# A change to a kernel

A Trainium2 kernel in raw Bass. Each change is traced through the code before it is run; then its result is given, and at the end why.

## The inputs

From the reference program:

~~~python
D_MODEL = 1024
BATCH = 1
SEQ = 512
DEPTH = 1
N_MEM = 256
D_MIX = D_MODEL
D_A = D_MIX // 4
D_B = D_MIX // 4
D_C = D_MIX // 2
H_A = 4
H_B = 4
H_C = 4
DH_A = D_A // H_A
DH_B = D_B // H_B
DH_C = D_C // H_C
CHUNK = 128
CONV_B = 31
CONV_C = 4
CONV_F = 3
N_XHEADS = 4
DH_X = D_MODEL // N_XHEADS
D_FF = ((8 * D_MODEL // 3 + 255) // 256) * 256
D_IN = 2 * D_A + 2 * D_B + 2 * D_C + 2 * H_C
RMS_EPS = 1e-6
LN_EPS = 1e-5
DEPTH_2 = 2
NSA_HEADS = 8
NSA_KV_GROUPS = 2
NSA_HPG = NSA_HEADS // NSA_KV_GROUPS
NSA_HEAD_DIM = 64
NSA_WIDTH = NSA_HEADS * NSA_HEAD_DIM
NSA_KV_WIDTH = NSA_KV_GROUPS * NSA_HEAD_DIM
NSA_N_KV = 6
CMP_BLOCK = 32
CMP_STRIDE = 16
SEL_BLOCK = 64
SEL_TOP_N = 16
WINDOW = 512
NSA_QBLOCK = 64
POOL_WINDOWS = (2, 4, 8, 16)
POOL_GROUPS = len(POOL_WINDOWS)
POOL_WIDTH = D_MODEL - NSA_WIDTH
POOL_GROUP_DIM = POOL_WIDTH // POOL_GROUPS
A_IN = NSA_WIDTH + NSA_N_KV * NSA_KV_WIDTH + 3 * NSA_HEADS + POOL_WIDTH
GLA_HEADS = 4
GLA_KEY_WIDTH = D_MODEL // 2
def setup_inputs(seed=0):
    out = dict(first_inputs(seed))
    for name, value in second_inputs(seed + 1).items():
        if name != "x":
            out[name + "_2"] = value
    return out
def setup_inputs(seed=0):
    import zlib
    import numpy as np
    out = dict(_drawn_inputs(seed))
    spreads = {}
    factors = {'b_igate': 64.0,
     'ln_a_g': 8.0,
     'ln_a_b': 8.0,
     'conv_b_b': 4.263,
     'gn_b_g': 8.0,
     'gn_b_b': 8.0,
     'conv_c_b': 3.972,
     'hn_c_g': 7.498,
     'skip_c': 8.0,
     'norm_x_g': 8.0,
     'norm_mem_g': 8.0,
     'norm_ffn_g': 4.052,
     'conv_f_b': 5.231,
     'a_cmp_pos_2': 7.066,
     'a_cmp_b1_2': 39.956,
     'c_gate_b_2': 5.258}
    for name, (base, spread) in spreads.items():
        noise = np.random.default_rng([zlib.crc32(name.encode()), seed]).standard_normal(out[name].shape)
        drawn = base * np.exp(spread * noise) if base else spread * noise
        out[name] = __import__('jax').numpy.asarray(drawn.astype(out[name].dtype))
    for name, factor in factors.items():
        out[name] = (out[name] * factor).astype(out[name].dtype)
    return out
~~~

## The kernel

This version passes the check below. Parts that the changes do not touch are left out, as marked.

~~~python
from contextlib import ExitStack
import numpy as np
import concourse.bass as bass
from concourse import mybir
F32 = mybir.dt.float32
F32R = mybir.dt.float32r
ACT = mybir.ActivationFunctionType
ALU = mybir.AluOpType
AX = mybir.AxisListType
P = 128
D = 1024
S = 512
MEM = 256
KC = D // P
TB = S // P
DFF = 2816
FC = DFF // P
HID = 4096
GROUPS = HID // P // KC
CONV_B, CONV_C, CONV_F = 31, 4, 3
RING = 4
TILE = KC * P
RMS_EPS, LN_EPS = 1e-6, 1e-5
ALPHA = 4.0 ** 0.25
N_CMP, CMP_BLOCK, CMP_STRIDE = 31, 32, 16
# ... lines 26 to 31 left out
START, END = {}, {}
_at = 0
for _name, _n in STAGES:
# ... lines 35 to 42 stand in the diff
          ("ln1_g", 16), ("ln1_b", 16), ("ln2_g", 16), ("ln2_b", 16),
          ("conv_b_w", 2 * CONV_B), ("conv_b_b", 2), ("gn_b_g", 2), ("gn_b_b", 2),
# ... lines 45 to 52 left out
def columns(table):
    at, out = 0, {}
# ... lines 55 to 65 left out
def weight_stream(i):
# ... lines 67 to 69 left out
    def add(w, cols, k0=0, kc=KC):
        tiles.append(tile_of(w, k0, kc, cols))
# ... lines 72 to 85 left out
    for half in range(2):
# ... lines 87 to 112 left out
    def mlp(layer):
        for g in range(GROUPS):
            for j in range(KC):
                add(i["mlp_w1_2"][layer], chunk(g * KC + j))
            for c in range(KC):
                add(i["mlp_w2_2"][layer], chunk(c), g * KC, KC)
# ... lines 119 to 122 left out
    for half in range(2):
# ... lines 124 to 134 left out
def pack(table, values):
    where, width = columns(table)
    out = np.zeros((P, width), np.float32)
    for name, (at, n) in where.items():
# ... lines 139 to 200 left out
def memory_map(nc):
    m = {}
    at = 16512
    def place(name, shape, dtype, offset):
        m[name] = nc.alloc_sbuf_tensor_at(name, [P] + shape, dtype, offset=offset, align_bytes=4)[:]
# ... lines 206 to 210 left out
    def fill(start, table):
        for name, shape in table:
            place(name, shape, F32, start)
            start += 4 * int(np.prod(shape))
        return start
# ... lines 216 to 230 left out
    place("small1", [columns(SMALL1)[1]], F32, small)
    place("small2", [columns(SMALL2)[1]], F32, small)
    arena = fill(at, [("sq", [2, S]), ("xt", [2, S]), ("rstd", [S]), ("mean", [S])])
# ... lines 234 to 239 stand in the diff
    fill(x, [("row_t", [S]), ("row_F", [S]), ("row_M", [S]), ("row_em", [S]), ("row_den", [S]),
             ("q_c", [S]), ("k_c", [S]), ("v_c", [TB, P]), ("w_c", [TB, S]), ("p_c", [TB, S])])
    place("mn_hi", [KC, MEM], F32R, y)
# ... lines 243 to 270 left out
class Program:
    def __init__(self, nc, ctx, dram):
        self.nc, self.ctx, self.dram = nc, ctx, dram
        self.m = memory_map(nc)
        self.acc = ctx.enter_context(nc.psum_tensor("acc", [P, RING, 512], F32))[:]
        self.misc = ctx.enter_context(nc.psum_tensor("misc", [P, 4, 512], F32))[:]
# ... lines 277 to 279 left out
    def sem(self, name):
        if name not in self.sems:
            self.sems[name] = self.ctx.enter_context(self.nc.semaphore(name))
        return self.sems[name]
    def view(self, name):
        for tensor, where in self.tables:
            if name in where:
                at, n = where[name]
                return tensor[:, at:at + n]
        raise KeyError(name)
    def col(self, name, c, rows=P):
        return self.view(name)[0:rows, c:c + 1]
class Own:
    def __init__(self, engine, sem, base=0):
        self.engine, self.sem, self.base, self.n = engine, sem, base, 0
    def mark(self, instruction):
        instruction.then_inc(self.sem, 1)
        self.n += 1
        return self.n
    def settle(self, n=None):
        self.engine.wait_ge(self.sem, self.base + (self.n if n is None else n))
    def link(self, instruction):
        self.mark(instruction)
        self.settle()
def blk(b, n=P):
    return slice(b * n, (b + 1) * n)
def bf(ap):
    return ap.bitcast(F32)
def tensor_program(pr, pe):
    nc, m, acc, misc, sem = pr.nc, pr.m, pr.acc, pr.misc, pr.sem
    mm, turn = nc.tensor.matmul, nc.tensor.transpose
    ident, ones = pr.view("ident"), pr.view("ones")
    x_hi, x_lo, y_hi, y_lo = m["x_hi"], m["x_lo"], m["y_hi"], m["y_lo"]
    def claim(t):
# ... lines 314 to 322 stand in the diff
            if ready:
                pe.wait_ge(sem(ready), first + k)
            mm(out, m["w_hi"][:, slot, k], hi[:, k, 0:n], start=k == 0, stop=False)
# ... lines 326 to 331 stand in the diff
        pe.wait_ge(sem("tile_out"), t0)
        for j in range(tiles):
            claim(t0 + j)
            w_hi, w_lo = (m[w][:, (t0 + j) % RING].rearrange("p k n -> p (k n)") for w in ("w_hi", "w_lo"))
            for b in range(blocks):
                per_bank = 512 // width
                first, final = b % per_bank == 0, b % per_bank == per_bank - 1
                out = acc[:, (t0 + b // per_bank) % RING, blk(b % per_bank, width)]
                for i in range(per):
                    k = j * per + i
                    mm(out, hi[:, k, blk(b)], w_hi[:, blk(i, width)], start=k == 0 and first, stop=False)
                    mm(out, hi[:, k, blk(b)], w_lo[:, blk(i, width)], start=False, stop=False)
                    last = mm(out, lo[:, k, blk(b)], w_hi[:, blk(i, width)], start=False,
# ... lines 345 to 370 stand in the diff
    ws = pr.view("wsT").rearrange("p (h t) -> p h t", h=4)
# ... lines 372 to 384 left out
        last = turn(misc[:, 3, blk(sb, 4)], m["z"][0:4, 0, blk(sb)], ident[0:4, 0:4])
# ... lines 386 to 389 left out
    def std_mean(i, src, avg, ready, count):
        pe.wait_ge(sem(ready), count)
# ... lines 392 to 407 left out
    for head in range(4):
# ... lines 409 to 416 left out
        for tb in range(TB):
            at = CONV_C - 1 + tb * P
# ... lines 419 to 453 left out
                pe.wait_ge(sem("tile_out"), END["xq"])
# ... lines 455 to 461 left out
    for head in range(4):
# ... lines 463 to 472 left out
        for e in range(2):
# ... lines 474 to 476 left out
            for mb in range(2):
                last = mm(acc[:, c % 4, :], m["mem_v"][:, mb, blk(c)], m["pt_x"][:, mb], start=mb == 0, stop=mb == 1)
            last.then_inc(sem("xa_o"), 1)
    pe.wait_ge(sem("xa_y"), KC)
# ... lines 481 to 488 stand in the diff
                  ready="glu_hidden" if c == 0 else None, first=8 * g + 1)
    with pe.Fori(0, 2) as g:
        glu_group(g, g * 24 + START["glu0"], 8)
# ... lines 492 to 497 left out
        last = turn(misc[:, 2, tb * 32:tb * 32 + 24], m["gate_f"][0:24, blk(tb)], ident[0:24, 0:24])
# ... lines 499 to 515 left out
    pe.wait_ge(sem("tile_out"), START["nsa_in"] + 11)
    for g in range(2):
        for tb in range(TB):
            for c in range(4):
                at = (tb * 4 + c) * 32
# ... lines 521 to 532 left out
    pe.wait_ge(sem("tile_out"), END["nsa_in"])
# ... lines 534 to 567 left out
    pe.wait_ge(sem("pool_r"), 4)
# ... lines 569 to 590 stand in the diff
    for head in range(4):
        mm(misc[:, head, :], gate_w2[0:16, head], m["a_g"][0:16], start=True, stop=True).then_inc(sem("gla_z"), 1)
    for half in range(2):
# ... lines 594 to 614 left out
    def gla_out(head):
# ... lines 616 to 619 left out
        for n in range(8):
            for e in range(2):
                at = e * 256 + n // 2 * 64
# ... lines 623 to 633 left out
    pe.wait_ge(sem("tile_out"), END["gla_in"])
    for head in range(4):
        gla_out(head)
        gla_sum(head)
# ... lines 638 to 647 stand in the diff
    z = m["z"]
    own = Own(act, sem("act_step"))
    def out(t, slot, dst, func=ACT.Copy, src=None, **more):
        act.wait_ge(sem("tile_done"), t + 1)
        f(dst, acc[:, slot] if src is None else src, func, **more).then_inc(sem("tile_out"), 1)
    def out_wide(t, last, dst, func=ACT.Copy, src=None):
        act.wait_ge(sem("tile_done"), last + 1)
        f(dst, acc[:, t % RING] if src is None else src, func).then_inc(sem("tile_out"), 1)
# ... lines 656 to 683 stand in the diff
    out(0, 0, z[0:4, 1], src=acc[32:36, 0])
# ... lines 685 to 701 left out
    own.link(f(fr, fr, ACT.Identity, bias=pr.col("b_fgate", 0, 4)))
    own.link(f(rt, fr, ACT.Abs))
    own.link(f(rt, rt, ACT.Exp, scale=-1.0))
    f(rt, rt, ACT.Ln, bias=1.0).then_inc(sem("row_ln"), 1)
# ... lines 706 to 712 left out
    for half in range(2):
# ... lines 714 to 723 left out
        f(m["sq"][:, i % 2], src, ACT.Square).then_inc(sem("std_sq"), 1)
# ... lines 725 to 737 left out
    for head in range(4):
        for x, dst in enumerate((m["q_c"], m["k_c"], m["v_c"])):
            act.wait_ge(sem("qkv"), 3 * head + x + 1)
            src = misc[:, x, :] if x < 2 else misc[:, x, :].rearrange("p (b n) -> p b n", b=TB)
            f(dst, src, ACT.Copy).then_inc(sem("qkv_out"), 1)
        for sb in range(TB):
            act.wait_ge(sem("gap"), 4 * head + sb + 1)
            w = m["w_c"][:, sb, sb * P:]
            f(w, w, ACT.Exp, scale=-1.0).then_inc(sem("w_exp"), 1)
        act.wait_ge(sem("cell_sum"), head + 1)
        f(m["cell"][:, head], misc[:, 2, :], ACT.Copy).then_inc(sem("cell_out"), 1)
    act.wait_ge(sem("den_added"), 4)
    f(m["row_den"][0:4], m["row_den"][0:4], ACT.Abs).then_inc(sem("den_abs"), 1)
    for i in range(2, 6):
        std(i, m["cell"][:, i - 2])
# ... lines 753 to 760 stand in the diff
    def x_exp(head):
# ... lines 762 to 768 left out
    for head in range(4):
        if head < 3:
            x_exp(head + 1)
# ... lines 772 to 780 stand in the diff
            act.wait_ge(sem("glu_conv"), g * 8 + (j + 1))
            out(t, slot, m["g_in"][:, j % 2, CONV_F - 1:])
            act.wait_ge(sem("glu_conv"), g * 8 + (j + 3))
            f(m["g_act"][:, j % 2], m["g_act"][:, j % 2], ACT.Gelu).then_inc(sem("glu_gelu"), 1)
            if j < 2:
                act.wait_ge(sem("glu_resid"), g * 8 + 2)
# ... lines 787 to 804 stand in the diff
        out(t0 + j, (t0 + j) % RING, dst)
    for i in range(2):
        out_wide(t0 + 5 + i, t0 + 6, m["v_br"].rearrange("p r b n -> p b r n")[:, 2 * i:2 * i + 2],
# ... lines 808 to 813 left out
    f(m["gate_t"], misc[:, 2, 0:P].rearrange("p (b n) -> p b n", b=TB)[:, :, 0:24], ACT.Copy).then_inc(sem("gate_t"), 1)
# ... lines 815 to 819 left out
    f(m["kc"][:, 0:N_CMP], misc[:, 3, 0:N_CMP], ACT.Copy).then_inc(sem("cmp_kv_out"), 1)
    act.wait_ge(sem("cmp_kv"), 2)
    f(m["vc"][0:N_CMP], misc[0:N_CMP, 2, 256:384], ACT.Copy).then_inc(sem("cmp_kv_out"), 1)
# ... lines 823 to 825 left out
        f(e, e, ACT.Exp, scale=0.125).then_inc(sem("cmp_exp"), 1)
# ... lines 827 to 840 left out
    for i in range(16):
# ... lines 842 to 844 left out
        for sb in range(TB):
# ... lines 846 to 848 left out
            f(m["pt_n"][:, sb, sb * P:], misc[:, sb, sb * P:], ACT.Copy).then_inc(sem("n_pt"), 1)
        if i < 15:
            n_exp(i + 1, 2)
            n_exp(i + 1, 3)
# ... lines 853 to 881 stand in the diff
        out(t0 + 1 + c, (t0 + 1 + c) % RING, m["q_g"][:, c])
# ... lines 883 to 885 left out
    for head in range(4):
# ... lines 887 to 891 left out
        own.link(f(gt, gt, ACT.Exp, scale=-1.0))
        f(gt, gt, ACT.Ln, bias=1.0).then_inc(sem("gla_ln"), 1)
        act.wait_ge(sem("gla_b"), head + 1)
        f(gz, gb, ACT.Exp, scale=1.0 / 16).then_inc(sem("gla_exp"), 1)
        f(gt, gb, ACT.Exp, scale=-1.0 / 16).then_inc(sem("gla_exp"), 1)
# ... lines 897 to 899 left out
        f(gz, gz, ACT.Exp, scale=1.0 / 16).then_inc(sem("gla_exp"), 1)
# ... lines 901 to 906 left out
    def gla_kd(head):
        act.wait_ge(sem("gla_turned"), head + 1)
        f(m["kd_tok"], misc[:, 3, :].rearrange("p (b n) -> p b n", b=TB), ACT.Copy).then_inc(sem("gla_kd"), 1)
    gla_kd(0)
    for head in range(4):
# ... lines 912 to 914 left out
        for odd in range(2):
# ... lines 916 to 918 left out
            f(chunks(m["sq"]), src, ACT.Square).then_inc(sem("gla_sq"), 1)
            f(chunks(m["o_g"]), src, ACT.Copy).then_inc(sem("gla_o_out"), 1)
        act.wait_ge(sem("gla_ss"), head + 1)
# ... lines 922 to 935 stand in the diff
    z, h, xt = m["z"], m["h"], m["xt"]
    own = Own(dve, sem("dve_step"))
# ... lines 938 to 961 stand in the diff
    dve.wait_ge(sem("small1_in"), 16)
    ws = pr.view("wsT").rearrange("p (h t) -> p h t", h=4)
    dve.wait_ge(sem("norm_ready"), 2 * KC)
# ... lines 965 to 972 left out
    dve.wait_ge(sem("tile_out"), 5)
    before = own.n
    for j in range(CONV_C):
        for c in range(4):
            if j:
                own.settle(before + 4 * (j - 1) + c + 1)
            step = conv_step(m["xconv"][:, c], m["xc"][:, c, j:j + S], pr.col("conv_c_w", 4 * j + c),
# ... lines 980 to 984 left out
    dve.wait_ge(sem("tile_out"), 9)
    for c in range(2):
        own.mark(v.tensor_tensor(m["b_in"][:, c, CONV_B - 1:], m["b_in"][:, c, CONV_B - 1:], z[:, 2 + c], ALU.mult))
    dve.wait_ge(sem("tile_out"), 15)
# ... lines 989 to 992 left out
        last = v.bn_aggr(m["v_mv"][:, tb], m["v_stats"][:, tb])
# ... lines 994 to 1011 left out
    before = own.n - TB
# ... lines 1013 to 1017 left out
        last = v.tensor_tensor(vt[:, tb], vt[:, tb], pr.view("ln_a_b"), ALU.add)
    last.then_inc(sem("v_a_ready"), 1)
    before = own.n
    for j in range(CONV_B):
        for c in range(2):
# ... lines 1023 to 1026 left out
            step = conv_step(m["conv_b"][:, c], m["b_in"][:, c, j:j + S], pr.col("conv_b_w", 2 * j + c),
# ... lines 1028 to 1036 left out
    def centre(i, src):
        dve.wait_ge(sem("std_mean"), i + 1)
        v.tensor_tensor(src, src, misc[:, i % 2, :], ALU.subtract).then_inc(sem("std_centred"), 1)
# ... lines 1040 to 1089 left out
    for i in range(2, 6):
        centre(i, m["cell"][:, i - 2])
        if i >= 4:
# ... lines 1093 to 1099 stand in the diff
        own.link(v.tensor_reduce(m["xa_max"][:, tb:tb + 1], misc[:, tb % 2, 0:MEM], AX.X, ALU.max))
        v.tensor_scalar(m["xa_neg"][:, tb:tb + 1], m["xa_max"][:, tb:tb + 1], -1.0 / 16, None, ALU.mult)\
# ... lines 1102 to 1112 left out
    for i in range(16):
        if i < 15:
            x_max((i + 1) // 4, (i + 1) % 4)
        x_norm(i // 4, i % 4)
# ... lines 1117 to 1123 stand in the diff
    dve.wait_ge(sem("norm_ready"), chunks_before("ffn") + KC)
    for b in range(2):
        v.memset(xt[:, b, 0:1], 0.0).then_inc(sem("glu_resid"), 1)
# ... lines 1127 to 1133 stand in the diff
            return view[:, j:j + 9][:, bass.ds(g * 8, 1)]
        for j in range(n):
            t = t0 + 2 * j
            slot = (START["glu0"] + 2 * j) % RING
            src, dst = m["g_in"][:, j % 2], m["g_act"][:, j % 2]
            dve.wait_ge(sem("tile_out"), t + 1)
            step.link(v.tensor_scalar(dst, src[:, 0:S], scalar(conv_w[:, 0], j), scalar(conv_bias, j),
                                      ALU.mult, ALU.add))
            step.link(v.scalar_tensor_tensor(dst, src[:, 1:S + 1], scalar(conv_w[:, 1], j), dst, ALU.mult, ALU.add))
            v.scalar_tensor_tensor(dst, src[:, 2:S + 2], scalar(conv_w[:, 2], j), dst, ALU.mult, ALU.add)\
                .then_inc(sem("glu_conv"), 1)
            dve.wait_ge(sem("glu_gelu"), g * 8 + (j + 1))
# ... lines 1146 to 1158 stand in the diff
    own.mark(v.memset(m["u_n"][:, :, 0:16], 0.0))
    for i in range(2):
        dve.wait_ge(sem("tile_out"), t0 + 2 + i)
        halves = m["k_cmp"][:, i].rearrange("p (b j) -> p b j", j=CMP_STRIDE)
        for half in range(2):
# ... lines 1164 to 1191 left out
    dve.wait_ge(sem("tile_out"), END["nsa_in"])
    inv = pr.view("pool_inv").rearrange("p (g t) -> p g t", g=4)
    for g in range(4):
# ... lines 1195 to 1197 left out
        src = u
        for step in range(g + 1):
            d = 2 ** step
            lo = 2 * d - 1
# ... lines 1202 to 1238 left out
            n_max(i + 1, 3)
    n_y(3)
# ... lines 1241 to 1278 stand in the diff
    for head in range(4):
        dve.wait_ge(sem("gla_ln"), head + 1)
        own.link(v.scalar_tensor_tensor(gz, gz, 0.0, gt, ALU.min, ALU.subtract))
        v.tensor_tensor_scan(gb, pr.view("keep"), gz, 0.0, ALU.mult, ALU.add).then_inc(sem("gla_b"), 1)
# ... lines 1283 to 1291 left out
    dve.wait_ge(sem("tile_out"), END["gla_in"])
# ... lines 1293 to 1305 left out
    for head in range(4):
# ... lines 1307 to 1310 left out
        for e in range(2):
            c = 2 * head + e
            x = xt[:, e]
# ... lines 1314 to 1323 stand in the diff
        pool.wait_ge(sem("weights_in%d" % slot), turn * 16)
        if not isinstance(t, int) or t >= RING:
            pool.wait_ge(sem("tile_done"), t - RING + 1)
        pool.sem_inc(sem("tile_claimed"), 1)
        hi = m["w_hi"][:, slot].rearrange("p k n -> p (k n)")
        nc.gpsimd.tensor_scalar(hi, m["raw"][:, slot], 1.0, 0.0, ALU.mult, ALU.add).then_inc(sem("weights_high"), 1)
        pool.wait_ge(sem("weights_high"), t + 1)
        nc.gpsimd.tensor_tensor(m["w_lo"][:, slot].rearrange("p k n -> p (k n)"), m["raw"][:, slot], bf(hi),
                                ALU.subtract).then_inc(sem("weights_split"), 1)
    for slot in range(RING):
        split(slot, slot, 1)
    with pool.Fori(1, N_TILES // RING) as r:
        for slot in range(RING):
            split(slot, r * RING + slot, r + 1)
    for slot in range(N_TILES % RING):
# ... lines 1339 to 1352 stand in the diff
            sp.dma_start(m["raw"][:, slot], stream[bass.ds(r, 1), slot].rearrange("a p n -> p (a n)"))\
                .then_inc(sem("weights_in%d" % slot), 16)
    for slot in range(N_TILES % RING):
# ... lines 1356 to 1361 stand in the diff
        block = ctx.enter_context(nc.Block())
# ... lines 1363 to 1377 left out
def kernel(**inputs):
# ... lines 1379 to 1387 left out
    dram = {name: nc.dram_tensor(name + "_dram", a.shape, F32, kind="ExternalInput").ap() for name, a in arrays.items()}
    dram["out"] = nc.dram_tensor("out_dram", (P, KC, S), F32, kind="ExternalOutput").ap()
# ... lines 1390 to 1393 left out
~~~

## The check

Each version is built for the chip and then run in the instruction-level simulator with its race detector on. The run must end, and the outputs must be finite and agree with the reference within bounds. A version can fail by a data race, a semaphore race, a deadlock, NaN or inf, wrong values, a read of memory that it has not written, or a refusal by the build. The simulator fills memory that was never written with NaN and refuses most reads of bytes that still belong to an earlier tile.

## Change 1, to the kernel above

~~~diff
--- before.py
+++ after.py
@@ -35,8 +35,9 @@
     START[_name], END[_name] = _at, _at + _n
     _at += _n
 N_TILES = _at
-NORMS = ["mem", "mix", "xat", "ffn", "fin", "ln1a", "ln2a", "ln1b", "ln2b"]
+NORMS = ["mix", "mem", "xat", "ffn", "fin", "ln1a", "ln2a", "ln1b", "ln2b"]
 LAYER_NORMS = NORMS[5:]
+HALF = KC // 2
 def chunks_before(name):
     return KC * NORMS.index(name)
 PARAMS = [("norm_mix_g", 8), ("norm_x_g", 8), ("norm_mem_g", 8), ("norm_ffn_g", 8), ("final_g", 8),
@@ -234,6 +235,7 @@
     end = nc.sbuf_usable_end
     a = fill(arena, [("mem_k", [KC, MEM]), ("mem_v", [2, D])])
     place("mem_in", [KC, MEM], F32, arena)
+    fill(a, [("sum_sq", [S]), ("sum_h", [S])])
     e = fill(a, [("xc", [4, S + CONV_C - 1]), ("xconv", [4, S]), ("b_in", [2, S + CONV_B - 1]), ("v_tok", [TB, 256]),
                  ("v_stats", [TB, 6]), ("v_mv", [TB, 2]), ("v_rstd", [TB]), ("g_col", [TB, 4])])
     assert e <= end, (e, end)
@@ -314,9 +316,7 @@
         pe.wait_ge(sem("weights_split"), t + 1)
         if not isinstance(t, int) or t >= RING:
             pe.wait_ge(sem("tile_out"), t - RING + 1)
-    def dense(t, slot, hi, lo, kc=KC, n=S, norm=None, ready=None, first=1):
-        if norm:
-            ready, first = "norm_ready", chunks_before(norm) + 1
+    def dense(t, slot, hi, lo, kc=KC, n=S, ready=None, first=1):
         claim(t)
         out = acc[:, slot, 0:n]
         for k in range(kc):
@@ -326,6 +326,19 @@
             mm(out, m["w_hi"][:, slot, k], lo[:, k, 0:n], start=False, stop=False)
             last = mm(out, m["w_lo"][:, slot, k], hi[:, k, 0:n], start=False, stop=k == kc - 1)
         last.then_inc(sem("tile_done"), 1)
+    def opening(t0, first_tile, norm):
+        slots = [(first_tile + j) % RING for j in range(3)]
+        for j in range(3):
+            claim(t0 + j)
+        for k in range(KC):
+            pe.wait_ge(sem("norm_ready"), chunks_before(norm) + k + 1)
+            for slot in slots:
+                out = acc[:, slot]
+                mm(out, m["w_hi"][:, slot, k], x_hi[:, k], start=k == 0, stop=False)
+                mm(out, m["w_hi"][:, slot, k], x_lo[:, k], start=False, stop=False)
+                last = mm(out, m["w_lo"][:, slot, k], x_hi[:, k], start=False, stop=k == KC - 1)
+                if k == KC - 1:
+                    last.then_inc(sem("tile_done"), 1)
     def tokens(t0, width, hi, lo, blocks):
         per = TILE // width
         tiles = KC // per
@@ -345,26 +358,29 @@
                               stop=k == KC - 1 and final)
             last.then_inc(sem("tile_done"), 1)
     def stage(name, hi, lo, n, at=0, width=S, norm=None, ready=None):
-        for i in range(n):
+        if norm:
+            opening(START[name], START[name], norm)
+        for i in range(3 if norm else 0, n):
             t = START[name] + at + i
-            dense(t, t % RING, hi, lo, n=width, norm=norm if i == 0 else None, ready=ready if i == 0 else None)
+            dense(t, t % RING, hi, lo, n=width, ready=ready if i == 0 else None)
     def sum_squares(name, n=S):
-        for k in range(KC):
-            pe.wait_ge(sem("norm_sq"), chunks_before(name) + k + 1)
-            mm(misc[:, 1, 0:n], ones, m["sq"][:, k % 2, 0:n], start=k == 0, stop=k == KC - 1)\
-                .then_inc(sem("norm_summed"), 1)
-    def sum_features(name, resid, first):
-        for k in range(KC):
-            pe.wait_ge(sem(resid), first + k)
-            last = mm(misc[:, 0, :], ones, m["h"][:, k], start=k == 0, stop=k == KC - 1)
-        last.then_inc(sem("ln_mean"), 1)
+        pe.wait_ge(sem("norm_added"), chunks_before(name) + KC)
+        mm(misc[:, 1, 0:n], ones, m["sum_sq"][:, 0:n], start=True, stop=True).then_inc(sem("norm_summed"), 1)
+    def sum_features(name, part):
+        i = LAYER_NORMS.index(name)
+        pe.wait_ge(sem("ln_sum"), 2 * i + part + 1)
+        if part:
+            pe.wait_ge(sem("ln_mean_out"), 3 * i + 1)
+        mm(misc[:, 0, :], ones, m["sum_h"], start=True, stop=True).then_inc(sem("ln_mean"), 1)
     pe.wait_ge(sem("const_in"), 16)
+    sum_squares("mix")
+    opening(0, 0, "mix")
+    pe.wait_ge(sem("norm_rstd"), 1)
     sum_squares("mem", MEM)
-    sum_squares("mix")
-    stage("mix_in", x_hi, x_lo, 13, norm="mix")
+    stage("mix_in", x_hi, x_lo, 10, at=3)
     tokens(13, 256, x_hi, x_lo, TB)
     stage("mix_in", x_hi, x_lo, 2, at=15)
-    pe.wait_ge(sem("norm_ready"), KC)
+    pe.wait_ge(sem("norm_ready"), chunks_before("mem") + KC)
     stage("mem_kv", m["mn_hi"], m["mn_lo"], 8, width=MEM)
     for half in range(2):
         tokens(START["mem_kv"] + 8 + 4 * half, 512, m["mn_hi"], m["mn_lo"], MEM // P)
@@ -481,8 +497,9 @@
     stage("xo", y_hi, y_lo, KC)
     sum_squares("ffn")
     def glu_group(g, t0, n):
-        for j in range(2 * n):
-            dense(t0 + j, (START["glu0"] + j) % RING, x_hi, x_lo, norm="ffn" if j == 0 else None)
+        opening(t0, START["glu0"], "ffn")
+        for j in range(3, 2 * n):
+            dense(t0 + j, (START["glu0"] + j) % RING, x_hi, x_lo)
         for c in range(KC):
             j = 2 * n + c
             dense(t0 + j, (START["glu0"] + j) % RING, y_hi, y_lo, kc=n,
@@ -569,22 +586,33 @@
     for g in range(4):
         mm(misc[:, g, :], pool_w[:, g], m["u_n"][:, g, 16:], start=True, stop=True).then_inc(sem("pool_o"), 1)
     pe.wait_ge(sem("n_y"), KC)
-    stage("nsa_out", y_hi, y_lo, KC)
-    def layer_norm(name, resid, first):
-        sum_features(name, resid, first)
-        sum_squares(name)
-    def mlp(name, norm, hidden):
-        with pe.Fori(0, GROUPS) as g:
-            t0 = g * 16 + START[name]
-            for j in range(16):
-                slot = (START[name] + j) % RING
-                if j < 8:
-                    dense(t0 + j, slot, x_hi, x_lo, norm=norm if j == 0 else None)
-                else:
-                    dense(t0 + j, slot, y_hi, y_lo, ready=hidden if j == 8 else None, first=g * 8 + 1)
-    layer_norm("ln1a", "nsa_resid", 1)
-    mlp("mlp_a", "ln1a", "mlp_a_hidden")
-    layer_norm("ln2a", "mlp_a_resid", 8 + 8 * (GROUPS - 1) + 1)
+    def normed_stage(name, norm):
+        for c in range(KC):
+            if c == HALF + 1:
+                sum_features(norm, 0)
+            dense(START[name] + c, (START[name] + c) % RING, y_hi, y_lo)
+        sum_features(norm, 1)
+        sum_squares(norm)
+    def mlp_group(name, g, norm, hidden, next_norm=None):
+        t0 = g * 16 + START[name]
+        opening(t0, START[name], norm)
+        for j in range(3, 16):
+            slot = (START[name] + j) % RING
+            if j < 8:
+                dense(t0 + j, slot, x_hi, x_lo)
+            else:
+                if next_norm and j == 8 + HALF + 1:
+                    sum_features(next_norm, 0)
+                dense(t0 + j, slot, y_hi, y_lo, ready=hidden if j == 8 else None, first=g * 8 + 1)
+        if next_norm:
+            sum_features(next_norm, 1)
+            sum_squares(next_norm)
+    def mlp(name, norm, hidden, next_norm):
+        with pe.Fori(0, GROUPS - 1) as g:
+            mlp_group(name, g, norm, hidden)
+        mlp_group(name, GROUPS - 1, norm, hidden, next_norm)
+    normed_stage("nsa_out", "ln1a")
+    mlp("mlp_a", "ln1a", "mlp_a_hidden", "ln2a")
     stage("gla_in", x_hi, x_lo, 9, norm="ln2a")
     gate_w2 = pr.view("gate_w2").rearrange("p (h n) -> p h n", h=4)
     pe.wait_ge(sem("tile_out"), START["gla_in"] + 1)
@@ -638,10 +666,8 @@
         if head < 3:
             gla_local(head + 1)
     pe.wait_ge(sem("gla_y"), KC)
-    stage("gla_out", y_hi, y_lo, KC)
-    layer_norm("ln1b", "gla_resid", 1)
-    mlp("mlp_b", "ln1b", "mlp_b_hidden")
-    layer_norm("ln2b", "mlp_b_resid", 8 + 8 * (GROUPS - 1) + 1)
+    normed_stage("gla_out", "ln1b")
+    mlp("mlp_b", "ln1b", "mlp_b_hidden", "ln2b")
 def scalar_program(pr, act):
     nc, m, acc, misc, sem = pr.nc, pr.m, pr.acc, pr.misc, pr.sem
     f = nc.scalar.activation
@@ -656,28 +682,65 @@
     def rsqrt(dst, src, scale, eps, name):
         own.link(f(dst, src, ACT.Ln, bias=eps, scale=scale))
         f(dst, dst, ACT.Exp, scale=-0.5).then_inc(sem(name), 1)
-    def squares(name, src, n=S, ready=None, first=1, eps=RMS_EPS):
-        before = chunks_before(name)
+    def square(name, k, src, n=S):
+        if k >= 2:
+            act.wait_ge(sem("norm_added"), chunks_before(name) + k - 1)
+        f(m["sq"][:, k % 2, 0:n], src[:, k], ACT.Square).then_inc(sem("norm_sq"), 1)
+    def rms_rstd(name, n=S):
+        act.wait_ge(sem("norm_summed"), NORMS.index(name) + 1)
+        rsqrt(m["rstd"][:, 0:n], misc[:, 1, 0:n], 1.0 / D, RMS_EPS, "norm_rstd")
+    def residual_rms(name, resid, first, take_out):
         for k in range(KC):
-            if ready:
-                act.wait_ge(sem(ready), first + k)
-            if k >= 2:
-                act.wait_ge(sem("norm_summed"), before + k - 1)
-            f(m["sq"][:, k % 2, 0:n], src[:, k], ACT.Square).then_inc(sem("norm_sq"), 1)
-        act.wait_ge(sem("norm_summed"), before + KC)
-        rsqrt(m["rstd"][:, 0:n], misc[:, 1, 0:n], 1.0 / D, eps, "norm_rstd")
-    def residual_out(name, resid):
+            take_out(k)
+            if k:
+                act.wait_ge(sem(resid), first + k - 1)
+                square(name, k - 1, m["h"])
+        act.wait_ge(sem(resid), first + KC - 1)
+        square(name, KC - 1, m["h"])
+        rms_rstd(name)
+    def residual_ln(name, resid, first, take_out):
+        i = LAYER_NORMS.index(name)
+        for k in range(HALF + 1):
+            take_out(k)
+        act.wait_ge(sem("ln_mean"), 2 * i + 1)
+        f(m["mean"], misc[:, 0, :], ACT.Copy, scale=1.0 / (HALF * P)).then_inc(sem("ln_mean_out"), 1)
+        for k in range(HALF):
+            act.wait_ge(sem("ln_centred"), HALF * i + k + 1)
+            square(name, k, m["h"])
+        for k in range(HALF, KC):
+            if k > HALF:
+                take_out(k)
+            act.wait_ge(sem(resid), first + k)
+            square(name, k, m["h"])
+        act.wait_ge(sem("ln_mean"), 2 * i + 2)
+        f(m["mean"], misc[:, 0, :], ACT.Copy, scale=1.0 / D).then_inc(sem("ln_mean_out"), 1)
+        act.wait_ge(sem("norm_added"), chunks_before(name) + KC)
+        f(m["sq"][:, 0], misc[:, 0, :], ACT.Square, scale=1.0 / D).then_inc(sem("ln_mean_out"), 1)
+        act.wait_ge(sem("ln_var"), i + 1)
+        rsqrt(m["rstd"], m["rstd"], 1.0, LN_EPS, "norm_rstd")
+        bias, at = name[:3] + "_b", KC * (name[3] == "b")
         for k in range(KC):
+            act.wait_ge(sem("ln_scaled"), KC * i + k + 1)
+            b = pr.col(bias, at + k)
+            f(m["h"][:, k], m["xt"][:, k % 2], ACT.Identity, bias=b).then_inc(sem("ln_out"), 1)
+            if name != LAYER_NORMS[-1]:
+                f(m["x_hi"][:, k], m["xt"][:, k % 2], ACT.Identity, bias=b).then_inc(sem("ln_out"), 1)
+    def stage_out(name, resid):
+        def take_out(k):
             t = START[name] + k
             if k >= RING:
                 act.wait_ge(sem(resid), k - RING + 1)
             out(t, t % RING, z[:, t % RING])
+        return take_out
     act.dma_start(m["small1"], pr.dram["small1"]).then_inc(sem("small1_in"), 16)
+    for k in range(KC):
+        act.wait_ge(sem("x_in"), 16 * (k // HALF + 1))
+        square("mix", k, m["h"])
+    rms_rstd("mix")
     act.wait_ge(sem("mem_in"), 16)
-    squares("mem", m["mem_in"], MEM)
-    act.wait_ge(sem("x_in"), 16)
-    act.wait_ge(sem("norm_ready"), KC)
-    squares("mix", m["h"])
+    for k in range(KC):
+        square("mem", k, m["mem_in"], MEM)
+    rms_rstd("mem", MEM)
     act.wait_ge(sem("par_in"), 16)
     act.wait_ge(sem("tile_done"), 1)
     own.mark(f(z[0:4, 0], acc[0:4, 0], ACT.Identity, bias=pr.col("b_igate", 0, 4)))
@@ -753,8 +816,7 @@
         if i >= 3:
             std_rstd(i - 1)
     std_rstd(5)
-    residual_out("mix_out", "mix_resid")
-    squares("xat", m["h"], ready="mix_resid")
+    residual_rms("xat", "mix_resid", 1, stage_out("mix_out", "mix_resid"))
     for c in range(KC):
         t = START["xq"] + c
         out(t, t % RING, m["q_x"][:, c])
@@ -772,9 +834,8 @@
         act.wait_ge(sem("xa_turned"), head + 1)
         for mb in range(2):
             f(m["pt_x"][:, mb], misc[:, 2 + mb, :], ACT.Copy).then_inc(sem("xa_pt"), 1)
-    residual_out("xo", "xo_resid")
-    squares("ffn", m["h"], ready="xo_resid")
-    def glu_group(g, t0, n):
+    residual_rms("ffn", "xo_resid", 1, stage_out("xo", "xo_resid"))
+    def glu_group(g, t0, n, norm=None):
         for j in range(n):
             t = t0 + 2 * j
             slot = (START["glu0"] + 2 * j) % RING
@@ -787,18 +848,22 @@
             else:
                 act.wait_ge(sem("glu_hidden"), g * 8 + (j - 1))
             out(t + 1, (slot + 1) % RING, z[:, (slot + 1) % RING])
-        for c in range(KC):
+        def take_out(c):
             t = t0 + 2 * n + c
             slot = (START["glu0"] + 2 * n + c) % RING
             if c >= RING:
                 act.wait_ge(sem("glu_resid"), g * 8 + (2 + c - RING + 1))
             out(t, slot, z[:, slot])
+        if norm:
+            residual_rms(norm, "glu_resid", 2 + g * 8 + 1, take_out)
+        else:
+            for c in range(KC):
+                take_out(c)
     with act.Fori(0, 2) as g:
         glu_group(g, g * 24 + START["glu0"], 8)
-    glu_group(2, START["glu2"], 6)
+    glu_group(2, START["glu2"], 6, "fin")
     act.dma_start(m["small2"], pr.dram["small2"]).then_inc(sem("small2_in"), 16)
     act.dma_start(m["w_cmp"], pr.dram["w_cmp"]).then_inc(sem("w_cmp_in"), 16)
-    squares("fin", m["h"], ready="glu_resid", first=2 + 16 + 1)
     t0 = START["nsa_in"]
     out(t0, t0 % RING, m["gate_f"][0:24], ACT.Sigmoid, src=acc[0:24, t0 % RING])
     for dst, j in ((m["k_cmp"][:, 0], 1), (m["k_cmp"][:, 1], 2), (m["k_br"][:, 0], 3), (m["k_br"][:, 1], 4)):
@@ -853,29 +918,25 @@
     for g in range(4):
         act.wait_ge(sem("pool_o"), g + 1)
         f(m["u_n"][:, g, 16:], misc[:, g, :], ACT.Copy, scale=pr.col("pool_scale", g)).then_inc(sem("pool_out"), 1)
-    residual_out("nsa_out", "nsa_resid")
-    def layer_norm(name):
-        i = LAYER_NORMS.index(name)
-        act.wait_ge(sem("ln_mean"), i + 1)
-        f(m["mean"], misc[:, 0, :], ACT.Copy, scale=1.0 / D).then_inc(sem("ln_mean_out"), 1)
-        squares(name, m["h"], ready="ln_centred", first=KC * i + 1, eps=LN_EPS)
-    def mlp(name):
+    residual_ln("ln1a", "nsa_resid", 1, stage_out("nsa_out", "nsa_resid"))
+    def mlp(name, norm):
         hidden, resid = sem(name + "_hidden"), sem(name + "_resid")
-        with act.Fori(0, GROUPS) as g:
+        def mlp_out(g, j):
+            t, slot = g * 16 + (START[name] + j), (START[name] + j) % RING
+            if j < 4:
+                act.wait_ge(resid, g * 8 + (j + 5))
+            elif j < 12:
+                act.wait_ge(hidden, g * 8 + (j - 3))
+            else:
+                act.wait_ge(resid, g * 8 + (8 + j - 8 - RING + 1))
+            out(t, slot, z[:, slot], ACT.Relu if j < 8 else ACT.Copy)
+        with act.Fori(0, GROUPS - 1) as g:
             for j in range(16):
-                t, slot = g * 16 + (START[name] + j), (START[name] + j) % RING
-                if j < 4:
-                    act.wait_ge(resid, g * 8 + (j + 5))
-                elif j < 8:
-                    act.wait_ge(hidden, g * 8 + (j - 3))
-                elif j < 12:
-                    act.wait_ge(hidden, g * 8 + (j - 3))
-                else:
-                    act.wait_ge(resid, g * 8 + (8 + j - 8 - RING + 1))
-                out(t, slot, z[:, slot], ACT.Relu if j < 8 else ACT.Copy)
-    layer_norm("ln1a")
-    mlp("mlp_a")
-    layer_norm("ln2a")
+                mlp_out(g, j)
+        for j in range(8):
+            mlp_out(GROUPS - 1, j)
+        residual_ln(norm, name + "_resid", 8 * GROUPS + 1, lambda c: mlp_out(GROUPS - 1, 8 + c))
+    mlp("mlp_a", "ln2a")
     t0 = START["gla_in"]
     out(t0, t0 % RING, m["a_g"][0:16], src=acc[0:16, t0 % RING])
     for c in range(4):
@@ -922,14 +983,8 @@
         rsqrt(m["rstd"], acc[:, 2 * ((head + 1) % 2), :], 1.0 / 256, LN_EPS, "gla_rstd")
         if head < 3:
             gla_kd(head + 1)
-    residual_out("gla_out", "gla_resid")
-    layer_norm("ln1b")
-    mlp("mlp_b")
-    layer_norm("ln2b")
-    for k in range(KC):
-        act.wait_ge(sem("norm_ready"), chunks_before("ln2b") + k + 1)
-        act.dma_start(pr.dram["out"][:, k], m["h"][:, k]).then_inc(sem("stored"), 16)
-    act.wait_ge(sem("stored"), 16 * KC)
+    residual_ln("ln1b", "gla_resid", 1, stage_out("gla_out", "gla_resid"))
+    mlp("mlp_b", "ln2b")
 def vector_program(pr, dve):
     nc, m, acc, misc, sem = pr.nc, pr.m, pr.acc, pr.misc, pr.sem
     v = nc.vector
@@ -938,24 +993,120 @@
     def split(src, hi, lo, name, step=own):
         step.link(v.tensor_copy(hi, src))
         v.tensor_tensor(lo, src, bf(hi), ALU.subtract).then_inc(sem(name), 1)
+    def add_squares(name, k, n=S):
+        if k == 0:
+            return
+        before = chunks_before(name)
+        dve.wait_ge(sem("norm_sq"), before + k + 1)
+        total, sq = m["sum_sq"][:, 0:n], m["sq"][:, :, 0:n]
+        if k == 1:
+            if before:
+                dve.wait_ge(sem("norm_summed"), NORMS.index(name))
+            v.tensor_tensor(total, sq[:, 0], sq[:, 1], ALU.add).then_inc(sem("norm_added"), 2)
+        else:
+            dve.wait_ge(sem("norm_added"), before + k)
+            v.tensor_tensor(total, total, sq[:, k % 2], ALU.add).then_inc(sem("norm_added"), 1)
     def rms(name, src, gain, hi, lo, n=S, keep=False):
+        def place(k):
+            return src[:, k] if keep else xt[:, k % 2, 0:n]
+        def scale(k):
+            return own.mark(v.scalar_tensor_tensor(place(k), src[:, k], pr.col(gain, k), m["rstd"][:, 0:n],
+                                                   ALU.mult, ALU.mult))
+        before = chunks_before(name)
         dve.wait_ge(sem("norm_rstd"), NORMS.index(name) + 1)
+        scaled = scale(0)
         for k in range(KC):
-            x = src[:, k] if keep else xt[:, k % 2, 0:n]
-            own.link(v.scalar_tensor_tensor(x, src[:, k], pr.col(gain, k), m["rstd"][:, 0:n], ALU.mult, ALU.mult))
-            split(x, hi[:, k], lo[:, k], "norm_ready")
-    def residual(name, resid, scale=1.0):
+            own.settle(scaled)
+            high = own.mark(v.tensor_copy(hi[:, k], place(k)))
+            if k + 1 < KC:
+                if k:
+                    dve.wait_ge(sem("norm_ready"), before + k)
+                scaled = scale(k + 1)
+            own.settle(high)
+            v.tensor_tensor(lo[:, k], place(k), bf(hi[:, k]), ALU.subtract).then_inc(sem("norm_ready"), 1)
+    def residual_rms(name, add):
         for k in range(KC):
+            add(k)
+            if k >= 2:
+                add_squares(name, k - 1)
+        add_squares(name, KC - 1)
+    def residual_ln(name, resid, first, prescale, add):
+        i = LAYER_NORMS.index(name)
+        total, mean = m["sum_h"], m["mean"]
+        for k in range(HALF):
+            add(k)
+            if k == 0:
+                continue
+            dve.wait_ge(sem(resid), first + k)
+            if k == 1:
+                if i:
+                    dve.wait_ge(sem("ln_mean"), 2 * i)
+                own.link(v.tensor_tensor(total, h[:, 0], h[:, 1], ALU.add))
+            elif k < HALF - 1:
+                own.link(v.tensor_tensor(total, total, h[:, k], ALU.add))
+            else:
+                v.tensor_tensor(total, total, h[:, k], ALU.add).then_inc(sem("ln_sum"), 1)
+        dve.wait_ge(sem("ln_mean_out"), 3 * i + 1)
+        for k in range(HALF):
+            v.tensor_tensor(h[:, k], h[:, k], mean, ALU.subtract).then_inc(sem("ln_centred"), 1)
+        for k in range(HALF, KC):
+            shifted = own.mark(v.scalar_tensor_tensor(h[:, k], h[:, k], prescale, mean, ALU.mult, ALU.subtract))
+        own.mark(v.scalar_tensor_tensor(total, mean, -float(HALF), total, ALU.mult, ALU.add))
+        for k in range(1, HALF):
+            add_squares(name, k)
+        own.settle()
+        for k in range(HALF, KC):
+            add(k, plain=True)
+            dve.wait_ge(sem(resid), first + k)
+            if k < KC - 1:
+                own.link(v.tensor_tensor(total, total, h[:, k], ALU.add))
+            else:
+                v.tensor_tensor(total, total, h[:, k], ALU.add).then_inc(sem("ln_sum"), 1)
+            add_squares(name, k)
+        gain, at = name[:3] + "_g", KC * (name[3] == "b")
+        dve.wait_ge(sem("norm_summed"), NORMS.index(name) + 1)
+        dve.wait_ge(sem("ln_mean_out"), 3 * i + 3)
+        v.scalar_tensor_tensor(m["rstd"], misc[:, 1, :], 1.0 / D, m["sq"][:, 0], ALU.mult, ALU.subtract)\
+            .then_inc(sem("ln_var"), 1)
+        def centre(k):
+            return own.mark(v.tensor_tensor(h[:, k], h[:, k], mean, ALU.subtract))
+        last_norm = name == LAYER_NORMS[-1]
+        outs = 1 if last_norm else 2
+        before = KC * 2 * i
+        centred = [centre(k) for k in range(3)]
+        dve.wait_ge(sem("norm_rstd"), NORMS.index(name) + 1)
+        def rest(k):
+            dve.wait_ge(sem("ln_out"), before + 2 * (k + 1))
+            v.tensor_tensor(m["x_lo"][:, k], h[:, k], bf(m["x_hi"][:, k]), ALU.subtract).then_inc(sem("norm_ready"), 1)
+        for k in range(KC):
+            own.settle(centred[k])
+            if k >= 2:
+                dve.wait_ge(sem("ln_out"), before + outs * (k - 1))
+            v.scalar_tensor_tensor(xt[:, k % 2], h[:, k], pr.col(gain, at + k), m["rstd"], ALU.mult, ALU.mult)\
+                .then_inc(sem("ln_scaled"), 1)
+            if k + 3 < KC:
+                centred.append(centre(k + 3))
+            if k and not last_norm:
+                rest(k - 1)
+        if not last_norm:
+            rest(KC - 1)
+    def stage_add(name, resid, scale=1.0):
+        def add(k, plain=False):
             t = START[name] + k
             dve.wait_ge(sem("tile_out"), t + 1)
-            if scale == 1.0:
+            if scale == 1.0 or plain:
                 v.tensor_tensor(h[:, k], h[:, k], z[:, t % RING], ALU.add).then_inc(sem(resid), 1)
             else:
                 v.scalar_tensor_tensor(h[:, k], h[:, k], scale, z[:, t % RING], ALU.mult, ALU.add)\
                     .then_inc(sem(resid), 1)
+        return add
+    for k in range(1, KC):
+        add_squares("mix", k)
     dve.wait_ge(sem("par_in"), 16)
+    rms("mix", h, "norm_mix_g", m["x_hi"], m["x_lo"])
+    for k in range(1, KC):
+        add_squares("mem", k, MEM)
     rms("mem", m["mem_in"], "norm_mem_g", m["mn_hi"], m["mn_lo"], MEM)
-    rms("mix", h, "norm_mix_g", m["x_hi"], m["x_lo"])
     own.mark(v.memset(m["xc"][:, :, 0:CONV_C - 1], 0.0))
     own.mark(v.memset(m["b_in"][:, :, 0:CONV_B - 1], 0.0))
     dve.wait_ge(sem("const_in"), 16)
@@ -1093,7 +1244,7 @@
             cell_final(i - 2)
     cell_final(4)
     cell_final(5)
-    residual("mix_out", "mix_resid")
+    residual_rms("xat", stage_add("mix_out", "mix_resid"))
     rms("xat", h, "norm_x_g", m["x_hi"], m["x_lo"])
     def x_max(head, tb):
         dve.wait_ge(sem("xa_scores"), 4 * head + tb + 1)
@@ -1117,7 +1268,7 @@
         if i % 4 == 3 and i > 3:
             x_out(i // 4 - 1)
     x_out(3)
-    residual("xo", "xo_resid")
+    residual_rms("ffn", stage_add("xo", "xo_resid"))
     rms("ffn", h, "norm_ffn_g", m["x_hi"], m["x_lo"])
     for b in range(2):
         v.memset(m["g_in"][:, b, 0:CONV_F - 1], 0.0).then_inc(sem("glu_conv"), 1)
@@ -1127,7 +1278,7 @@
     dve.wait_ge(sem("glu_resid"), 2)
     conv_w = pr.view("conv_f_w").rearrange("p (j f) -> p j f", j=CONV_F)
     conv_bias = pr.view("conv_f_b")
-    def glu_group(g, t0, n, step):
+    def glu_group(g, t0, n, step, norm=None):
         def scalar(view, j):
             if isinstance(g, int):
                 return view[:, 8 * g + j:8 * g + j + 1]
@@ -1146,13 +1297,18 @@
             dve.wait_ge(sem("tile_out"), t + 2)
             step.link(v.tensor_tensor(xt[:, j % 2], dst, z[:, (slot + 1) % RING], ALU.mult))
             split(xt[:, j % 2], m["y_hi"][:, j], m["y_lo"][:, j], "glu_hidden", step)
-        for c in range(KC):
+        def add(c):
             dve.wait_ge(sem("tile_out"), t0 + (2 * n + c + 1))
             slot = (START["glu0"] + 2 * n + c) % RING
             v.tensor_tensor(h[:, c], h[:, c], z[:, slot], ALU.add).then_inc(sem("glu_resid"), 1)
+        if norm:
+            residual_rms(norm, add)
+        else:
+            for c in range(KC):
+                add(c)
     with dve.Fori(0, 2) as g:
         glu_group(g, g * 24 + START["glu0"], 8, Own(dve, sem("glu_step"), g * 32))
-    glu_group(2, START["glu2"], 6, Own(dve, sem("glu_tail_step")))
+    glu_group(2, START["glu2"], 6, Own(dve, sem("glu_tail_step")), "fin")
     rms("fin", h, "final_g", m["x_hi"], m["x_lo"], keep=True)
     t0 = START["nsa_in"]
     pos = pr.view("cmp_pos").rearrange("p (i j) -> p i j", i=2)
@@ -1241,38 +1397,28 @@
     for g in range(4):
         dve.wait_ge(sem("pool_out"), g + 1)
         split(m["u_n"][:, g, 16:], m["y_hi"][:, 4 + g], m["y_lo"][:, 4 + g], "n_y")
-    residual("nsa_out", "nsa_resid", ALPHA)
-    def layer_norm(name, gain, bias, at, halves=True):
-        dve.wait_ge(sem("ln_mean_out"), LAYER_NORMS.index(name) + 1)
-        for k in range(KC):
-            v.tensor_tensor(h[:, k], h[:, k], m["mean"], ALU.subtract).then_inc(sem("ln_centred"), 1)
-        dve.wait_ge(sem("norm_rstd"), NORMS.index(name) + 1)
-        for k in range(KC):
-            own.link(v.scalar_tensor_tensor(h[:, k], h[:, k], pr.col(gain, at + k), m["rstd"], ALU.mult, ALU.mult))
-            shift = v.tensor_scalar(h[:, k], h[:, k], pr.col(bias, at + k), None, ALU.add)
-            if halves:
-                own.link(shift)
-                split(h[:, k], m["x_hi"][:, k], m["x_lo"][:, k], "norm_ready")
-            else:
-                shift.then_inc(sem("norm_ready"), 1)
-    def mlp(name):
+    residual_ln("ln1a", "nsa_resid", 1, ALPHA, stage_add("nsa_out", "nsa_resid", ALPHA))
+    def mlp(name, norm):
         hidden, resid = name + "_hidden", name + "_resid"
         for k in range(KC):
             v.tensor_scalar(h[:, k], h[:, k], ALPHA, None, ALU.mult).then_inc(sem(resid), 1)
         dve.wait_ge(sem(resid), KC)
-        with dve.Fori(0, GROUPS) as g:
-            step = Own(dve, sem(name + "_step"), g * 16)
-            for j in range(16):
+        def up(g, step):
+            for j in range(8):
                 t, slot = g * 16 + (START[name] + j), (START[name] + j) % RING
                 dve.wait_ge(sem("tile_out"), t + 1)
-                if j < 8:
-                    step.link(v.tensor_tensor(xt[:, j % 2], z[:, slot], z[:, slot], ALU.mult))
-                    split(xt[:, j % 2], m["y_hi"][:, j], m["y_lo"][:, j], hidden, step)
-                else:
-                    v.tensor_tensor(h[:, j - 8], h[:, j - 8], z[:, slot], ALU.add).then_inc(sem(resid), 1)
-    layer_norm("ln1a", "ln1_g", "ln1_b", 0)
-    mlp("mlp_a")
-    layer_norm("ln2a", "ln2_g", "ln2_b", 0)
+                step.link(v.tensor_tensor(xt[:, j % 2], z[:, slot], z[:, slot], ALU.mult))
+                split(xt[:, j % 2], m["y_hi"][:, j], m["y_lo"][:, j], hidden, step)
+        def down(g, c):
+            dve.wait_ge(sem("tile_out"), g * 16 + (START[name] + 8 + c + 1))
+            v.tensor_tensor(h[:, c], h[:, c], z[:, (START[name] + 8 + c) % RING], ALU.add).then_inc(sem(resid), 1)
+        with dve.Fori(0, GROUPS - 1) as g:
+            up(g, Own(dve, sem(name + "_step"), g * 16))
+            for c in range(KC):
+                down(g, c)
+        up(GROUPS - 1, own)
+        residual_ln(norm, resid, 8 * GROUPS + 1, 1.0, lambda c, plain=False: down(GROUPS - 1, c))
+    mlp("mlp_a", "ln2a")
     t0 = START["gla_in"]
     gz, gt, gb = m["gz"], m["gt"], m["gb"]
     per_chunk = gb.rearrange("p (n c) -> p n c", c=GLA_CHUNK)
@@ -1314,10 +1460,8 @@
             own.link(v.scalar_tensor_tensor(x, m["o_g"][:, e], pr.col("gla_g", e), m["rstd"], ALU.mult, ALU.mult))
             own.link(v.tensor_tensor(x, x, m["r_g"][:, c], ALU.mult))
             split(x, m["y_hi"][:, c], m["y_lo"][:, c], "gla_y")
-    residual("gla_out", "gla_resid", ALPHA)
-    layer_norm("ln1b", "ln1_g", "ln1_b", 8)
-    mlp("mlp_b")
-    layer_norm("ln2b", "ln2_g", "ln2_b", 8, halves=False)
+    residual_ln("ln1b", "gla_resid", 1, ALPHA, stage_add("gla_out", "gla_resid", ALPHA))
+    mlp("mlp_b", "ln2b")
 def gpsimd_program(pr, pool):
     nc, m, sem = pr.nc, pr.m, pr.sem
     def split(slot, t, turn):
@@ -1339,14 +1483,16 @@
         split(slot, N_TILES // RING * RING + slot, N_TILES // RING + 1)
 def sync_program(pr, sp):
     m, sem, dram = pr.m, pr.sem, pr.dram
-    sp.dma_start(m["mem_in"], dram["mem"]).then_inc(sem("mem_in"), 16)
-    sp.dma_start(m["h"], dram["x"]).then_inc(sem("x_in"), 16)
+    for half in range(2):
+        k = blk(half, HALF)
+        sp.dma_start(m["h"][:, k], dram["x"][:, k]).then_inc(sem("x_in"), 16)
     sp.dma_start(m["const"], dram["const"]).then_inc(sem("const_in"), 16)
     sp.dma_start(m["par"], dram["par"]).then_inc(sem("par_in"), 16)
     rounds = N_TILES // RING
     stream = dram["weights"][0:rounds * RING].rearrange("(r j) p n -> r j p n", j=RING)
     for slot in range(RING):
         sp.dma_start(m["raw"][:, slot], dram["weights"][slot]).then_inc(sem("weights_in%d" % slot), 16)
+    sp.dma_start(m["mem_in"], dram["mem"]).then_inc(sem("mem_in"), 16)
     with sp.Fori(1, rounds) as r:
         for slot in range(RING):
             sp.wait_ge(sem("weights_split"), r * RING + (slot - RING + 1))
@@ -1356,6 +1502,10 @@
         sp.wait_ge(sem("weights_split"), (rounds - 1) * RING + slot + 1)
         sp.dma_start(m["raw"][:, slot], dram["weights"][rounds * RING + slot])\
             .then_inc(sem("weights_in%d" % slot), 16)
+    for k in range(KC):
+        sp.wait_ge(sem("ln_out"), 2 * KC * (len(LAYER_NORMS) - 1) + k + 1)
+        sp.dma_start(dram["out"][:, k], m["h"][:, k]).then_inc(sem("stored"), 16)
+    sp.wait_ge(sem("stored"), 16 * KC)
 def build(nc, dram):
     with ExitStack() as ctx:
         pr = Program(nc, ctx, dram)
~~~

### Trace

Step 1. Hunks in order.
- NORMS puts mix before mem; HALF = 4.
- memory_map adds sum_sq and sum_h at offset `a`, with the returned end dropped.
- Tensor: dense loses `norm`. `opening` interleaves three tiles over k. sum_squares becomes one matmul into misc bank 1, sum_features one into misc bank 0. The start is reordered, and mlp peels its last group.
- Scalar: square, rms_rstd, residual_rms and residual_ln; semaphores norm_added, ln_mean_out, ln_var, ln_scaled, ln_out. The x_in wait is split, and the store leaves this queue.
- Vector: add_squares, pipelined rms, residual_ln, stage_add, peeled mlp.
- Sync: `h` arrives in two DMAs on x_in, mem_in is loaded later, and the output is stored here.

Step 2. Space. mem_k is 8*256*4 = 8192 bytes and mem_v is 8192, so `a` = arena + 16384. sum_sq and sum_h take 2048 each from `a`, and `e = fill(a, [("xc", ...` starts at the same `a`. Does xc meet sum_sq too early? The scalar queue evacuates tile 0 only after `rms_rstd("mem", MEM)`, which waits norm_summed 2. By then the PE has read the mem total. The vector memset of xc follows rms("mem"), behind norm_rstd 2. Sharing is ordered at the start. xat's sums come after all cell_final calls. Later tenants of this region are in left-out lines, so their overlap cannot be judged.

Step 3. Start order on the PE. Is there a cycle? sum_squares("mix") waits norm_added 8. The vector adds give 2 for k=1, then 1 for each of k=2..7, total 8. The square at k=2 waits norm_added 1, met by that 2; k=3 waits 2; k=7 waits 6. The add at k=2 waits norm_added 2, and at k=7 waits 7. All are reachable. opening(0,0,"mix") claims tiles 0..2, which need no tile_out, and waits norm_ready 1..8. The vector rms("mix") supplies these after norm_rstd 1. The PE then waits norm_rstd 1 before overwriting misc bank 1, which covers the scalar read. Mem follows with norm_added 16, norm_summed 2, norm_ready 16. No cycle.

Step 4. sq reuse. Mem's square 0 writes sq[0] after norm_summed 1, which follows norm_added 8, so both mix slots have been read. The first mem add waits norm_summed 1 before replacing sum_sq. Closed.

Step 5. Pipelined rms. For k=1, scale(2) writes xt[0]; `dve.wait_ge(sem("norm_ready"), before + k)` waits for lo(0), the last reader of xt[0]. At k=0, scale(1) writes xt[1], which is free within this rms. At k=7 nothing is scaled. `own.settle(high)` precedes the subtract. Ordered.

Step 6. The x load. Sync issues, with no wait between them:
`sp.dma_start(m["h"][:, k], dram["x"][:, k]).then_inc(sem("x_in"), 16)` for half 0 (chunks 0..3) and half 1 (chunks 4..7). The scalar queue runs `act.wait_ge(sem("x_in"), 16 * (k // HALF + 1))`: 16 for k=0..3, 32 for k=4..7. Can 16 be reached without half 0 having landed? Each DMA contributes sixteen increments of one from engines that finish independently. With 15 from the first and 1 from the second, x_in is 16 while one engine's share of chunks 0..3 is outstanding. The Trainium skill's DMA page states exactly this case: two DMAs in flight sharing a semaphore let the lower wait pass early, and completion is not FIFO on an issuing queue. Nothing else stands between. Sync does not wait on x_in between halves, and the scalar queue's small1 DMA is unrelated. The first reader is `f(m["sq"][:, k % 2, 0:n], src[:, k], ACT.Square)` with k=0. Thus different increments can meet the wait for 16. The wait for 32 is sound because it is the full total.

Step 7. Do other shared DMA semaphores have an intermediate wait? weights_in has one semaphore per slot, and a refill waits weights_split first. "stored" receives eight DMAs but is waited on only at 128. const_in, par_in and mem_in carry one DMA each. x_in is the only such case in printed code.

Step 8. opening with the ring. In glu_group, START["glu0"] gives three distinct slots of four; the claims wait tile_out t-3, so for t0+2 the wait is t0-1. That is the previous tile's evacuation, already due without new output. Three accumulations lie in three acc banks, and each starts at k=0 in its own bank, so no group clears another's bits.

Step 9. residual_ln. HALF chunks are added, total is summed, ln_sum = 2i+1. The PE sums after dense c=4, and the scalar queue takes tiles 0..4 out before waiting ln_mean 2i+1. Tile 4 waits resid 1, supplied by add(0). No cycle. The mean is scaled by 1/512 for the first half. First-half h becomes h-mean, the rest becomes prescale*h-mean, and total becomes total-4*mean, which matches the centred sum. The second mean uses 1/1024, and the variance is E[x²]-mean². The mathematics holds. Before mean is rewritten, `own.settle()` closes the vector reads and ln_sum 2i+2 follows.

Step 10. Tail of residual_ln. Scalar Square into sq[0] waits norm_added +8, so chunk 6 has been consumed. ln_mean_out then reaches 3i+3 before the vector reads sq[0]. In the scale loop, k=2 overwrites xt[0] after ln_out before+2, both scalar outputs of k=0. For ln2b, before = 8*2*3 = 48 and there is one output each. Sync waits 48+k+1 on in-order scalar increments, so each chunk is final before its store.

Step 11. Peeled mlp. The final group's first resid value is 8*GROUPS+1 = 33: eight prescale increments plus 24 from three groups, then one. The final `up` uses `own`, whose count continues from unlooped marks. Consistent.

Step 12. `then_inc(sem("norm_added"), 2)` on a compute instruction: the skill's overview says compute semaphores step by 1. Whether the build refuses 2 is not stated, so this remains a lesser risk.

Step 13. Ranking. The x_in wait for 16 is met at the kernel's very beginning and is exposed by structure: two unordered DMAs feed one intermediate threshold. The early read of h is its consequence, so a data-race report is the nearest alternative, with the step of 2 behind it. The forecast is a semaphore race on x_in.

Verdict before the run: it fails with a semaphore race (chance of passing: 10 in 100).

### Result

The version failed with a semaphore race.

~~~text
SemaphoreRace: Activation (I-294) waits for semaphore $100 x_in >= 16, which can be met by SP (I-144) (incremented it to 16) and also by SP (I-145) (incremented it to 32): on hardware the wait may pass after either.
~~~

## Trying a fix

Step 6 found this fault: the message's Activation I-294 is the wait on x_in for 16, and SP I-144 and I-145 are the loads of the two halves of h. Each half needs a semaphore of its own; no other printed wait has this slip.

~~~diff
--- before.py
+++ after.py
@@ -735,5 +735,5 @@
     act.dma_start(m["small1"], pr.dram["small1"]).then_inc(sem("small1_in"), 16)
     for k in range(KC):
-        act.wait_ge(sem("x_in"), 16 * (k // HALF + 1))
+        act.wait_ge(sem("x_in%d" % (k // HALF)), 16)
         square("mix", k, m["h"])
     rms_rstd("mix")
@@ -1486,5 +1486,5 @@
     for half in range(2):
         k = blk(half, HALF)
-        sp.dma_start(m["h"][:, k], dram["x"][:, k]).then_inc(sem("x_in"), 16)
+        sp.dma_start(m["h"][:, k], dram["x"][:, k]).then_inc(sem("x_in%d" % half), 16)
     sp.dma_start(m["const"], dram["const"]).then_inc(sem("const_in"), 16)
     sp.dma_start(m["par"], dram["par"]).then_inc(sem("par_in"), 16)
~~~

With one load per semaphore, 16 is the full total, so chunks 0 to 3 wait for the first half and chunks 4 to 7 for the second. Both loads stay in flight together. The patch uses one more semaphore. A left-out user of x_in would now wait for nothing, and later tenants of the space of sum_sq and sum_h may hide a second fault. The printed orders hold, so a pass is expected. Chance of passing: 82 in 100.

The patched version passed the check.

The run confirms that a semaphore for each half cures the fault: every wait on the load of `h` is now for the whole count of one DMA, while the two halves still travel together and no order is added. Nothing of the change is given up. The patched version was not run on a chip. A left-out wait on `x_in` could never be met, since nothing raises that semaphore any more; the run ended, so there is none.

## Why change 1 failed

The deciding rule, for a `>=` wait that counts a DMA's increments: an increment that the wait does not count is safe only when it is ordered after the wait or after the increments that are counted, and the second load's increments are ordered after neither. Before the change one DMA loaded `h`, and the wait was for its full 16.

A chip can compute wrong values here: the Trainium skill's DMA page reports stale partitions on trn2 for this pattern, so `square("mix", k, m["h"])` may, for `k` from 0 to 3, read partitions that have not landed.

The trace in hindsight. Steps 6 and 7 decided it, and both hold.

Step 8 is false in one phrase: the wait for t0-1 "is the previous tile's evacuation". Tile t raises `tile_out` to t+1, so the count t0-1 marks tile t0-2, which held the same slot as t0+2. Its conclusion stands.

Step 12's doubt is settled for the build and the simulator: the patched version keeps the `norm_added` increment of 2 and passes. Step 2 left the overlap with later tenants to left-out lines; the passing run shows none that the simulator objects to.

To carry over. When one DMA is split into several to start work earlier, check every wait on their shared semaphore: a threshold below the total of all DMAs that may be in flight does not show that any given one of them has landed in full. Either each piece has its own semaphore, or the wait is for the full total, or the later piece is issued only after that wait has passed or the earlier piece has landed.
